# A change to a kernel

A Trainium2 kernel in raw Bass. Each change is traced through the code before it is run; then its result is given, and at the end why.

## The inputs

From the reference program:

~~~python
D_MODEL = 1024
BATCH = 1
SEQ = 256
DEPTH = 2
CHUNK = 64
Q_BLOCK = 128
ROPE_THETA = 10000.0
NORM_EPS = 1e-6
N_EVEN = (DEPTH + 1) // 2
N_ODD = DEPTH // 2
A_HEADS = D_MODEL // 128
A_HEAD_DIM = 64
A_LEFT_CHUNKS = 8
A_BAND = (A_LEFT_CHUNKS + 1) * CHUNK
A_MAX_REL = 256
A_WIDTH = A_HEADS * A_HEAD_DIM
B_HEADS = D_MODEL // 128
B_NOPE_DIM = 64
B_ROPE_DIM = 32
B_V_DIM = 64
B_Q_LORA = D_MODEL // 4
B_KV_LORA = D_MODEL // 8
B_WIDTH = B_HEADS * B_V_DIM
EVEN_IN = 3 * A_WIDTH + B_Q_LORA + B_KV_LORA + B_ROPE_DIM
EVEN_MIX = A_WIDTH + B_WIDTH
C_HEAD_DIM = 64
C_HEADS = D_MODEL // (2 * C_HEAD_DIM)
C_WIDTH = C_HEADS * 2 * C_HEAD_DIM
FF_DENSE = 2816
N_EXPERTS = 8
TOP_K = 2
FF_EXPERT = 3584
kernel_name = "hybrid_chunk_causal_relpos_mla_diffattn_moe"
_drawn_inputs = setup_inputs
def setup_inputs(seed: int = 0) -> dict:
    key = jax.random.key(seed)
    ks = iter(jax.random.split(key, 32))
    f32 = jnp.float32
    def w(shape, fan_in):
        return jax.random.normal(next(ks), shape, f32) * (fan_in ** -0.5)
    def gain(shape):
        return 1.0 + 0.02 * jax.random.normal(next(ks), shape, f32)
    x = jax.random.normal(next(ks), (BATCH, SEQ, D_MODEL), f32)
    offset = jax.random.randint(next(ks), (BATCH, 1), 0, 16, dtype=jnp.int32) * CHUNK
    positions = (offset + jnp.arange(SEQ, dtype=jnp.int32)[None, :]).astype(jnp.int32)
    return {
        "x": x,
        "positions": positions,
        "mix_norm_g": gain((DEPTH, D_MODEL)),
        "ffn_norm_g": gain((DEPTH, D_MODEL)),
        "w_in_even": w((N_EVEN, D_MODEL, EVEN_IN), D_MODEL),
        "rel_bias_a": 0.5 * jax.random.normal(next(ks), (N_EVEN, A_HEADS, 2 * A_MAX_REL + 1), f32),
        "q_norm_b": gain((N_EVEN, B_Q_LORA)),
        "w_uq_b": w((N_EVEN, B_Q_LORA, B_HEADS * (B_NOPE_DIM + B_ROPE_DIM)), B_Q_LORA),
        "kv_norm_b": gain((N_EVEN, B_KV_LORA)),
        "w_ukv_b": w((N_EVEN, B_KV_LORA, B_HEADS * (B_NOPE_DIM + B_V_DIM)), B_KV_LORA),
        "w_out_even": w((N_EVEN, EVEN_MIX, D_MODEL), EVEN_MIX),
        "w_in_odd": w((N_ODD, D_MODEL, 3 * C_WIDTH), D_MODEL),
        "lambda_q1": 0.1 * jax.random.normal(next(ks), (N_ODD, C_HEAD_DIM), f32),
        "lambda_k1": 0.1 * jax.random.normal(next(ks), (N_ODD, C_HEAD_DIM), f32),
        "lambda_q2": 0.1 * jax.random.normal(next(ks), (N_ODD, C_HEAD_DIM), f32),
        "lambda_k2": 0.1 * jax.random.normal(next(ks), (N_ODD, C_HEAD_DIM), f32),
        "subln_g": gain((N_ODD, 2 * C_HEAD_DIM)),
        "w_out_odd": w((N_ODD, C_WIDTH, D_MODEL), C_WIDTH),
        "w_gu_dense": w((N_EVEN, D_MODEL, 2 * FF_DENSE), D_MODEL),
        "w_down_dense": w((N_EVEN, FF_DENSE, D_MODEL), FF_DENSE),
        "w_router": w((N_ODD, D_MODEL, N_EXPERTS), D_MODEL),
        "w_gu_moe": w((N_ODD, N_EXPERTS, D_MODEL, 2 * FF_EXPERT), D_MODEL),
        "w_down_moe": w((N_ODD, N_EXPERTS, FF_EXPERT, D_MODEL), FF_EXPERT),
        "final_norm_g": gain((D_MODEL,)),
    }
def setup_inputs(seed=0):
    import zlib
    import numpy as np
    out = dict(_drawn_inputs(seed))
    spreads = {}
    factors = {'q_norm_b': 6.061, 'lambda_q2': 8.0, 'subln_g': 2.889, 'final_norm_g': 2.889}
    for name, (base, spread) in spreads.items():
        noise = np.random.default_rng([zlib.crc32(name.encode()), seed]).standard_normal(out[name].shape)
        drawn = base * np.exp(spread * noise) if base else spread * noise
        out[name] = __import__('jax').numpy.asarray(drawn.astype(out[name].dtype))
    for name, factor in factors.items():
        out[name] = (out[name] * factor).astype(out[name].dtype)
    return out
~~~

## The kernel

This version passes the check below. Parts that the changes do not touch are left out, as marked.

~~~python
import concourse.bass as bass
from concourse import mybir
from contextlib import ExitStack
import numpy as np
P = 128
D = 1024
S = 256
TT = S // P
KB = D // P
EVEN_IN = 1952
A_HEADS, A_DH, A_REL = 8, 64, 513
B_HEADS, B_NOPE, B_ROPE, B_V = 8, 64, 32, 64
# ... lines 13 to 16 left out
N_EXP, FF_EXP = 8, 3584
EPS = 1e-6
NEG = -1.0e30
A_SCALE = A_DH ** -0.5
B_SCALE = B_QK ** -0.5
C_SCALE = C_DH ** -0.5
LAMBDA_INIT = 0.8 - 0.6 * float(np.exp(-0.3))
# ... lines 24 to 31 stand in the diff
T_FFN = 14
N_FULL = FF_DENSE // CH
T_IN1 = T_FFN + 6 * N_FULL + 3
T_OUT1 = T_IN1 + 12
T_MOE = T_OUT1 + 4
# ... lines 37 to 39 left out
TWO_PI = 2 * float(np.pi)
# ... lines 41 to 43 left out
def build(nc, a):
    F, R, I32 = mybir.dt.float32, mybir.dt.float32r, mybir.dt.int32
    ALU, ACT, AX = mybir.AluOpType, mybir.ActivationFunctionType, mybir.AxisListType
# ... lines 47 to 58 left out
    with ctx:
        def sb(name, shape, dt=F, where=ctx):
            return where.enter_context(nc.sbuf_tensor(name, shape, dt))
# ... lines 62 to 64 left out
        whi = [sb(f"whi{i}", [P, 2048], R) for i in range(SPLIT)]
        wlo = [sb(f"wlo{i}", [P, 2048], R) for i in range(SPLIT)]
        h = sb("h", [P, TT, D])
        gain_rows = sb("gain_rows", [4 * KB, P])
        gT = sb("gT", [P, 4 * KB])
        ident_r = sb("ident_r", [P, P], R)
        mask_r = sb("mask_r", [P, 64], R)
        consts = sb("consts_sb", [P, C_COLS])
        small_g = sb("small_g", [P, B_QL + B_KVL + C_DV])
        lam_in = sb("lam_in", [P, 4, C_DH])
        xn = sb("xn", [P, TT, D])
# ... lines 76 to 82 left out
        ms = sb("ms", [P, 32])
        rstd = sb("rstd", [P, 32])
        lam = sb("lam", [P, 8])
        mx = sb("mx", [P, 24, 4])
        nmx = sb("nmx", [P, 24, 4])
# ... lines 88 to 95 stand in the diff
        iota = consts[:, C_IOTA:C_IOTA + P]
# ... lines 97 to 102 stand in the diff
            xhi = sb("xhi", [P, KB, S], R, reuse)
            xlo = sb("xlo", [P, KB, S], R, reuse)
        with ExitStack() as reuse:
            qT = sb("qT", [P, KB, S], F, reuse)
            kT = sb("kT", [P, KB, S], F, reuse)
        hold = ctx.enter_context(nc.sbuf_tensor("hold_x", [P, 2 * KB * S], F))
        with ExitStack() as reuse:
# ... lines 110 to 113 left out
            qA = [sb(f"qA{i}", [P, 4, S], R, reuse) for i in range(2)]
            kA = [sb(f"kA{i}", [P, 4, S], R, reuse) for i in range(2)]
            bias = sb("bias", [P, A_HEADS, S], F, reuse)
            with ExitStack() as again:
                lat = sb("lat", [P, TT, B_QL + B_KVL], F, again)
                lhi = sb("lhi", [P, 3, S], R, again)
                llo = sb("llo", [P, 3, S], R, again)
# ... lines 121 to 130 left out
        with ExitStack() as reuse:
            vC = sb("vC", [P, TT, D], F, reuse)
            rotated = sb("rotated", [P, TT, D], F, reuse)
            qC = [sb(f"qC{i}", [P, KB, S], R, reuse) for i in range(2)]
            kC = [sb(f"kC{i}", [P, KB, S], R, reuse) for i in range(2)]
# ... lines 136 to 142 left out
        with ExitStack() as reuse:
            gain = [sb(f"gain{i}", [P, D], F, reuse) for i in range(2)]
            thi = sb("thi", [P, TT, D], R, reuse)
            tlo = sb("tlo", [P, TT, D], R, reuse)
            xghi = sb("xghi", [P, KB, P], R, reuse)
            xglo = sb("xglo", [P, KB, P], R, reuse)
            act_e = sb("act_e", [P, CH], F, reuse)
            hid_e = sb("hid_e", [P, CH], F, reuse)
            hehi = sb("hehi", [P, 4, P], R, reuse)
            helo = sb("helo", [P, 4, P], R, reuse)
            yhi = sb("yhi", [P, D], R, reuse)
            ylo = sb("ylo", [P, D], R, reuse)
            sel = sb("sel", [P, TT, P], R, reuse)
            selT = sb("selT", [P, S], R, reuse)
# ... lines 157 to 163 stand in the diff
            chosen = sb("chosen", [P, TT, 12], F, reuse)
            slot = sb("slot", [P, TT, 12], F, reuse)
            gate = sb("gate", [P, TT, 12], F, reuse)
            order = sb("order", [P, 16], F, reuse)
            order_i = sb("order_i", [P, 16], I32, reuse)
        ps = ctx.enter_context(nc.psum_tensor("ps", [P, 8, CH], F))
# ... lines 170 to 179 left out
        s_hiT, s_loT = sem("left_hi_ready"), sem("left_lo_ready")
        s_dve, s_pool, s_const = sem("vector_step"), sem("pool_step"), sem("exponent_set")
# ... lines 182 to 192 left out
        s_logT, s_logS = sem("logitsT_full"), sem("logitsT_ready")
        s_wr, s_log, s_dlt, s_ex, s_cho, s_rank, s_order = [sem(n) for n in (
            "router_split", "logits_full", "second_minus_first", "second_exp", "choice_ready", "ranks_full", "passes_ready")]
        s_tok, s_tlo = sem("tokens_hi"), sem("tokens_split")
# ... lines 197 to 202 left out
        s_fin, s_out = sem("final_normed"), sem("stored")
        use, uses, fulls = {}, [0] * 8, [0] * 8
        def plan(key, bank, counted=True):
            use[key] = (bank, fulls[bank], uses[bank])
            fulls[bank] += 1
# ... lines 208 to 214 stand in the diff
        def plan_heads(name, groups):
            for g in range(groups):
                plan((name, g), 4 + g % 2)
        UNITS0, UNITS = A_HEADS + B_HEADS, A_HEADS + B_HEADS + C_HEADS
        plan_left(0)
        plan_columns("in0", 3, 0)
        plan_columns("in0", 0, 1)
        plan("lat0", 4, counted=False)
        plan("lat1", 5, counted=False)
# ... lines 224 to 265 left out
        LEFT = {0: 4, 1: 10, 2: 14, 3: 18, 5: 22}
# ... lines 267 to 273 left out
        def _(sp):
# ... lines 275 to 343 left out
            sp.wait_ge(s_order, 1)
# ... lines 345 to 349 left out
            for t in range(TT):
                sp.dma_start(a["out"][0, t * P:(t + 1) * P, :], xn[:, t, :]).then_inc(s_out, 16)
            sp.wait_ge(s_out, 16 * TT)
        @block.scalar
        def _(act):
            done = [0]
            act.dma_start(consts[:], a["consts"]).then_inc(s_consts, 16)
# ... lines 357 to 363 left out
            with nc.allow_non_contiguous_dma(reason="256 positions, the router's short rows"):
                act.dma_start(pos_i[:], a["positions"].rearrange("a (t p) -> p (a t)", p=P)).then_inc(s_pos, 16)
                act.dma_start(wr[:], a["w_router"][0].rearrange("(k p) n -> p k n", p=P)).then_inc(s_wr_in, 16)
            def split(n):
# ... lines 368 to 371 left out
                nc.scalar.activation(whi[n % SPLIT][:, 0:w], raw[n % RAW][:, 0:w], ACT.Copy).then_inc(s_hi, 1)
            def upto(n):
                while done[0] <= n:
                    split(done[0])
                    done[0] += 1
# ... lines 377 to 380 left out
            def left_hi(stage, groups=range(4)):
                for g in groups:
                    wait_full(act, ("left", stage, g))
# ... lines 384 to 390 left out
                    nc.scalar.activation(xhi[:, 2 * g:2 * g + 2, :], bank(("left", stage, g)).rearrange(
                        "p (k s) -> p k s", k=2), ACT.Copy).then_inc(s_hiT, 1)
# ... lines 393 to 397 left out
            def heads_hi(name, dst, groups):
                for g in range(groups):
                    wait_full(act, (name, g))
                    nc.scalar.activation(dst[:, 2 * g:2 * g + 2, :].rearrange("p k s -> p (k s)"), bank((name, g)),
                                         ACT.Copy).then_inc(s_qkhi, 1)
            act.wait_ge(s_consts, 16)
            nc.scalar.activation(ident_r[:], ident, ACT.Copy)
            nc.scalar.activation(mask_r[:], mask, ACT.Copy).then_inc(s_fr, 1)
# ... lines 406 to 434 left out
            nc.scalar.activation(lhi[:, 0:2, :], bank("lat0").rearrange("p (k s) -> p k s", k=2), ACT.Copy).then_inc(s_hiT, 1)
            wait_full(act, "lat1")
            nc.scalar.activation(lhi[:, 2, :], bank("lat1")[:, 0:S], ACT.Copy).then_inc(s_hiT, 1)
# ... lines 438 to 484 left out
            def probs_out(u, dst):
# ... lines 486 to 488 left out
                nc.scalar.activation(dst[u % 2][:, :], ps[:, 4 + u % 2, 0:384], ACT.Copy).then_inc(s_pT, 1)
            def left1_hi(groups):
                for g in groups:
                    act.wait_ge(s_mix, 4 * g + 4)
                    nc.scalar.activation(xhi[:, 2 * g:2 * g + 2, :].rearrange("p k s -> p (k s)"),
                                         xn[:, g // 2, g % 2 * CH:(g % 2 + 1) * CH], ACT.Copy).then_inc(s_hiT, 1)
# ... lines 495 to 510 left out
            def hid_hi(j, k=4):
                act.wait_ge(f_t, j + 1)
                nc.scalar.activation(hidhi[:, 0:k, :], ps[:, 4:6, :].rearrange("p b (k s) -> p (b k) s", k=2)[:, 0:k, :],
                                     ACT.Copy).then_inc(f_hhi, 1)
# ... lines 515 to 518 left out
            with act.Fori(1, N_FULL) as j:
                def split_next(r):
# ... lines 521 to 523 left out
                    nc.scalar.activation(whi[n % SPLIT][:, :], raw[n % RAW][:, :], ACT.Copy).then_inc(s_hi, 1)
# ... lines 525 to 538 left out
            upto(T_LAST + 5)
            hid_hi(LAST, 2)
            upto(T_LAST + 6)
            left_hi(3)
            squares(MIX1)
# ... lines 544 to 550 stand in the diff
            act.wait_ge(s_used, T_IN1 + 10)
            act.wait_ge(s_rstd, RSTD[MIX1])
            for t in range(TT):
                copy_out(("in1", 4, t), vC[:, t, 0:CH], scale=scale_of(MIX1, t))
            heads_hi("kC", kC[0], 4)
# ... lines 556 to 559 left out
            upto(T_OUT1 + 2)
            exponentials(UNITS0)
            for i in range(C_HEADS + 1):
# ... lines 563 to 567 left out
                if i:
# ... lines 569 to 572 left out
                    for t in range(TT):
                        col = SUBLN + C_HEADS * t + hd
                        last = nc.scalar.activation(junk[:, t, :], xn[:, t, hd * C_DV:(hd + 1) * C_DV], ACT.Square,
                                                    accum_out=ssq[:, col:col + 1])
                    last.then_inc(s_sqc, 1)
                if i >= 4:
                    nc.scalar.activation(xhi[:, i - 4, :], ps[:, 6 + (u - 1) % 2, S:2 * S], ACT.Copy).then_inc(c_hi, 1)
            for i, n in enumerate((2, 1)):
                act.wait_ge(c_t, i + 1)
                nc.scalar.activation(xhi[:, C_HEADS - 3 + 2 * i:C_HEADS - 3 + 2 * i + n, :].rearrange("p k s -> p (k s)"),
# ... lines 583 to 595 stand in the diff
                act.wait_ge(m_x, p + 1)
                nc.scalar.activation(xghi[:], ps[:, 6:8, :].rearrange("p b (k s) -> p (b k) s", k=4),
                                     ACT.Copy).then_inc(m_xhi, 1)
            def output_hi(p):
                act.wait_ge(m_auxr, p + 1)
                act.wait_ge(s_used, p * M_TILES + (T_MOE + M_TILES))
                nc.scalar.activation(yhi[:], ps[:, 3:5, :].rearrange("p b n -> p (b n)"), ACT.Copy,
                                     scale=gslot[:, 0:1]).then_inc(m_yhi, 1)
            def expert_pass(p, first):
                def split_tile(i, turns=0):
                    n = T_MOE + i
                    act.wait_ge(s_raw[n % RAW], p * (16 * M_CH) + turns * 16 + raw_count(n))
                    act.wait_ge(s_used, p * M_TILES + turns * 6 + (n - SPLIT + 1))
                    nc.scalar.activation(whi[n % SPLIT][:, :], raw[n % RAW][:, :], ACT.Copy).then_inc(s_hi, 1)
                def silu_e():
                    nc.scalar.activation(act_e[:], ps[:, 0, :], ACT.Silu).then_inc(m_act, 1)
                def hid_hi_e(j):
                    act.wait_ge(m_t, p * M_CH + j + 1)
                    nc.scalar.activation(hehi[:], ps[:, 2, :].rearrange("p (k s) -> p k s", k=4),
                                         ACT.Copy).then_inc(m_thi, 1)
# ... lines 616 to 620 left out
                act.wait_ge(s_used, p * M_TILES + (T_MOE + 2))
# ... lines 622 to 624 left out
                with act.Fori(1, M_CH) as j:
                    split_tile(6, turns=j - 1)
                    split_tile(7, turns=j - 1)
                    act.wait_ge(s_used, p * M_TILES + j * 6 + T_MOE)
# ... lines 629 to 637 left out
            act.wait_ge(s_order, 1)
# ... lines 639 to 645 left out
        def _(pool):
            steps = [0]
            def step(i):
                i.then_inc(s_pool, 1)
                steps[0] += 1
            def settle():
                pool.wait_ge(s_pool, steps[0])
# ... lines 653 to 662 left out
            pool.tensor_tensor(bias[0:64, :, 0:64], bias[0:64, :, 0:64],
                               spread(mask[0:64, :], [64, A_HEADS, 64], 1), ALU.add).then_inc(s_bias, 1)
# ... lines 665 to 688 left out
            for t in range(TT):
                x1, x2 = qB[:, t, :, 64:80], qB[:, t, :, 80:96]
                c, s = [spread(trig[:, i, t, 0:16], [P, B_HEADS, 16], 1) for i in (2, 3)]
                for i, (x, y) in enumerate(((x1, c), (x2, s), (x1, s), (x2, c))):
                    step(pool.tensor_tensor(ropeQ[:, i, :, :], x, y, ALU.mult))
                settle()
                pool.tensor_tensor(x1, ropeQ[:, 0, :, :], ropeQ[:, 1, :, :], ALU.subtract).then_inc(s_rope, 1)
                pool.tensor_tensor(x2, ropeQ[:, 2, :, :], ropeQ[:, 3, :, :], ALU.add).then_inc(s_rope, 1)
# ... lines 697 to 699 left out
            pool.wait_ge(s_rstd, 4)
            for table in (cc, ss):
                for t in range(TT):
                    pool.tensor_scalar(table[:, t, :], table[:, t, :], rstd[:, 2 * MIX1 + t:2 * MIX1 + t + 1], None,
                                       ALU.mult).then_inc(s_tab, 1)
# ... lines 705 to 710 stand in the diff
            done, steps = [0], [0]
            def step(i):
                i.then_inc(s_dve, 1)
                steps[0] += 1
            def settle():
                dve.wait_ge(s_dve, steps[0])
            def upto(n):
                while done[0] <= n:
                    m = done[0]
                    dve.wait_ge(s_hi, m + 1)
                    w = width_of(m)
                    dve.tensor_tensor(wlo[m % SPLIT][:, 0:w], raw[m % RAW][:, 0:w], whi[m % SPLIT][:, 0:w].bitcast(F),
                                      ALU.subtract).then_inc(s_lo, 1)
                    done[0] += 1
            def mean(c0, n, width, stride=1):
                cols = slice(c0, c0 + (n - 1) * stride + 1, stride)
                return dve.tensor_scalar(ms[:, cols], ssq[:, cols],
                                         1.0 / width, EPS, ALU.mult, ALU.add)
# ... lines 729 to 731 left out
            def norm(k, gains, done_sem):
                dve.wait_ge(s_rstd, RSTD[k])
                dve.wait_ge(s_gain[gains], 16)
                for t in range(TT):
                    dve.scalar_tensor_tensor(xn[:, t, :], h[:, t, :], rstd[:, 2 * k + t:2 * k + t + 1], gain[gains][:, :],
                                             ALU.mult, ALU.mult).then_inc(done_sem, 1)
            def left_lo(stage, groups=range(4)):
                for g in groups:
                    dve.wait_ge(s_hiT, LEFT[stage] - 3 + g)
                    key = ("left", stage, g)
                    if stage in GAIN:
# ... lines 743 to 746 left out
                        last.then_inc(s_loT, 1)
                        continue
                    dve.tensor_tensor(xlo[:, 2 * g:2 * g + 2, :], bank(key).rearrange("p (k s) -> p k s", k=2),
                                      xhi[:, 2 * g:2 * g + 2, :].bitcast(F), ALU.subtract).then_inc(s_loT, 1)
            def heads_lo(name, dst, groups, first):
                for g in range(groups):
                    dve.wait_ge(s_qkhi, first + g + 1)
                    dve.tensor_tensor(dst[1][:, 2 * g:2 * g + 2, :].rearrange("p k s -> p (k s)"), bank((name, g)),
                                      dst[0][:, 2 * g:2 * g + 2, :].rearrange("p k s -> p (k s)").bitcast(F),
                                      ALU.subtract).then_inc(free[use[(name, g)][0]], 1)
            def add_columns(stage, c):
                for t in range(TT):
                    part = h[:, t, c * CH:(c + 1) * CH]
                    dve.tensor_tensor(part, part, bank((stage, c, t)), ALU.add).then_inc(s_res, 1)
            dve.wait_ge(s_gfull, 1)
            dve.tensor_copy(gT[:], ps[:, 0, 0:4 * KB]).then_inc(s_gT, 1)
# ... lines 763 to 786 left out
            dve.tensor_scalar(trig[:, 1, :, :], trig[:, 1, :, :], -1.0, TWO_PI / 4, ALU.mult, ALU.add).then_inc(s_trig, 1)
# ... lines 788 to 793 left out
            for t in range(TT):
                for i, (c0, c1) in enumerate(((0, B_QL), (B_QL, B_QL + B_KVL))):
                    col = LAT + 2 * t + i
                    dve.scalar_tensor_tensor(lat[:, t, c0:c1], proj[:, t, 1536 + c0:1536 + c1], rstd[:, col:col + 1],
                                             small_g[:, c0:c1], ALU.mult, ALU.mult).then_inc(s_lat, 1)
            upto(5)
            dve.wait_ge(s_hiT, 5)
            dve.tensor_tensor(llo[:, 0:2, :], bank("lat0").rearrange("p (k s) -> p k s", k=2), lhi[:, 0:2, :].bitcast(F),
                              ALU.subtract).then_inc(s_loT, 1)
            dve.wait_ge(s_hiT, 6)
            dve.tensor_tensor(llo[:, 2, :], bank("lat1")[:, 0:S], lhi[:, 2, :].bitcast(F), ALU.subtract).then_inc(s_loT, 1)
            step(dve.tensor_scalar(g_sub, g_sub, 1.0 - LAMBDA_INIT, None, ALU.mult))
            dve.wait_ge(s_lam_in, 64)
            for i in range(2):
                last = dve.tensor_tensor_reduce(out=lam_in[:, 2 * i, :], in0=lam_in[:, 2 * i, :], in1=lam_in[:, 2 * i + 1, :],
                                                scale=1.0, scalar=0.0, op0=ALU.mult, op1=ALU.add, accum_out=lam[:, i:i + 1])
            last.then_inc(s_lam, 1)
            upto(9)
            heads_lo("qA", qA, 2, 0)
            heads_lo("kA", kA, 2, 2)
            upto(11)
            for g in range(4):
                key = ("kB", g)
# ... lines 817 to 823 stand in the diff
                if u < A_HEADS:
                    if u >= 2:
                        dve.wait_ge(s_exp, u - 1)
                    for (c0, c1) in ((0, 128), (128, 384)):
                        n = c1 - c0
                        step(dve.scalar_tensor_tensor(biased[u % 2][:, c0:c1], ps[:, 2 * (u % 2), c0:c1], A_SCALE,
                                                      bias[:, u, n - 1::-1], ALU.mult, ALU.add))
                    settle()
                maps = 1 if u < UNITS0 else 2
                for m in range(maps):
                    for t, (c0, c1) in enumerate(((0, 128), (128, 384))):
                        col = 2 * m + t
                        src = biased[u % 2][:, c0:c1] if u < A_HEADS else ps[:, 2 * (u % 2) + m, c0:c1]
                        step(dve.reduce_max(mx[:, u, col:col + 1], src, AX.X))
                settle()
                scale = 1.0 if u < A_HEADS else B_SCALE if u < UNITS0 else C_SCALE
                dve.tensor_scalar(nmx[:, u, 0:2 * maps], mx[:, u, 0:2 * maps], -scale, None, ALU.mult).then_inc(s_nm, 1)
            def over_sum(u):
                dve.wait_ge(s_exp, u + 1)
                step(dve.reciprocal(rden[:, u, 0:2], den[:, u, 0:2]))
                settle()
                for t, (c0, c1) in enumerate(((0, 128), (128, 384))):
                    last = dve.tensor_scalar(probs[u % 2][:, c0:c1], probs[u % 2][:, c0:c1], rden[:, u, t:t + 1], None, ALU.mult)
                last.then_inc(s_prn, 1)
            def left1_lo(groups):
                for g in groups:
                    dve.wait_ge(s_hiT, LEFT[1] - 3 + g)
                    dve.tensor_tensor(xlo[:, 2 * g:2 * g + 2, :].rearrange("p k s -> p (k s)"),
                                      xn[:, g // 2, g % 2 * CH:(g % 2 + 1) * CH],
                                      xhi[:, 2 * g:2 * g + 2, :].rearrange("p k s -> p (k s)").bitcast(F),
                                      ALU.subtract).then_inc(s_loT, 1)
# ... lines 855 to 860 stand in the diff
                if u + 2 < UNITS0:
                    maxima(u + 2)
                if u == UNITS0 - 1:
                    left1_lo((0, 1, 2))
                dve.wait_ge(s_of, u + 1)
                rows, at = slice(64 * (u % 2), 64 * (u % 2) + 64), u // 2 % 4 * S
                dve.tensor_copy(xn[rows, u // 8, at:at + S], ps[rows, 6 + u % 2, 0:S]).then_inc(s_mix, 1)
# ... lines 868 to 877 left out
            def hidden(j, width=CH):
                dve.wait_ge(f_act, j + 1)
                for t in range(TT):
                    last = dve.scalar_tensor_tensor(hid[:, t, 0:width], ps[:, 2 + t, 0:width],
                                                    rstd[:, 2 * FFN0 + t:2 * FFN0 + t + 1], act_g[:, t, 0:width],
                                                    ALU.mult, ALU.mult)
                last.then_inc(f_h, 1)
            def hid_lo(j, k=4):
                dve.wait_ge(f_hhi, j + 1)
                dve.tensor_tensor(hidlo[:, 0:k, :], ps[:, 4:6, :].rearrange("p b (k s) -> p (b k) s", k=2)[:, 0:k, :],
                                  hidhi[:, 0:k, :].bitcast(F), ALU.subtract).then_inc(f_ht, 1)
            def add_down(t, half):
                part = h[:, t, half * CH:(half + 1) * CH]
                dve.tensor_tensor(part, part, ps[:, 6 + t, :], ALU.add).then_inc(f_add, 1)
# ... lines 892 to 894 left out
            with dve.Fori(1, N_FULL) as j:
                def split_next(r):
                    n = T_FFN + 4 + r
                    dve.wait_ge(s_hi, (j - 1) * 6 + (n + 1))
                    dve.tensor_tensor(wlo[n % SPLIT][:, :], raw[n % RAW][:, :], whi[n % SPLIT][:, :].bitcast(F),
                                      ALU.subtract).then_inc(s_lo, 1)
# ... lines 901 to 941 left out
            for c in range(4):
# ... lines 943 to 947 left out
                for t in range(TT):
# ... lines 949 to 951 left out
                    step(dve.tensor_tensor(r0, x, spread(cc[:, t, :], [P, 8, C_DH], 1), ALU.mult))
                    step(dve.tensor_tensor(r1[:, :, 0:32], x[:, :, 32:64], spread(ss[:, t, 0:32], [P, 8, 32], 1), ALU.mult))
                    dve.tensor_tensor(r1[:, :, 32:64], x[:, :, 0:32], spread(ss[:, t, 32:64], [P, 8, 32], 1),
                                      ALU.mult).then_inc(free[use[key][0]], 1)
                    settle()
                    wait_free(dve, key)
                    dve.tensor_tensor(rotated[:, t, c % 2 * CH:(c % 2 + 1) * CH], rot[0][:, :], rot[1][:, :],
                                      ALU.add).then_inc(s_rot, 1)
# ... lines 960 to 966 stand in the diff
            step(dve.tensor_scalar(lam[:, 5:6], lam[:, 4:5], LAMBDA_INIT, None, ALU.add))
# ... lines 968 to 974 stand in the diff
                settle()
                if u >= UNITS0 + 2:
                    dve.wait_ge(s_ptf, u - 1)
                for t, (c0, c1) in enumerate(((0, 128), (128, 384))):
                    step(dve.tensor_scalar(scaled2[:, c0:c1], probs1[u % 2][:, 1, c0:c1], rden[:, u, 2 + t:3 + t],
                                           lam[:, 5:6], ALU.mult, ALU.mult))
                settle()
                for t, (c0, c1) in enumerate(((0, 128), (128, 384))):
                    last = dve.scalar_tensor_tensor(diff[u % 2][:, c0:c1], probs1[u % 2][:, 0, c0:c1], rden[:, u, t:t + 1],
                                                    scaled2[:, c0:c1], ALU.mult, ALU.subtract)
                last.then_inc(s_diff, 1)
                dve.wait_ge(s_diff, u - UNITS0 + 1)
# ... lines 987 to 992 stand in the diff
                    difference(u + 1)
                if u + 2 < UNITS:
                    maxima(u + 2)
                if 0 <= i - 2 < C_HEADS:
                    hd = i - 2
                    dve.wait_ge(s_rstd, RSTD[MIX1] + 1 + hd)
                    for t in range(TT):
                        head = xn[:, t, hd * C_DV:(hd + 1) * C_DV]
                        col = SUBLN + C_HEADS * t + hd
                        last = dve.scalar_tensor_tensor(head, head, rstd[:, col:col + 1], g_sub, ALU.mult, ALU.mult)
                    last.then_inc(s_sub, 1)
                if u < UNITS:
                    dve.wait_ge(s_of, u + 1)
                    dve.tensor_copy(xn[:, :, i * C_DV:(i + 1) * C_DV],
# ... lines 1007 to 1010 left out
                if 0 <= i - 4 < C_HEADS - 3:
                    dve.wait_ge(c_hi, i - 3)
                    dve.tensor_tensor(xlo[:, i - 4, :], ps[:, 6 + (u - 1) % 2, S:2 * S], xhi[:, i - 4, :].bitcast(F),
                                      ALU.subtract).then_inc(c_lo, 1)
            for i, n in enumerate((2, 1)):
                dve.wait_ge(c_hi, C_HEADS - 2 + i)
                blocks = slice(C_HEADS - 3 + 2 * i, C_HEADS - 3 + 2 * i + n)
                dve.tensor_tensor(xlo[:, blocks, :].rearrange("p k s -> p (k s)"), ps[:, 4 + i, 0:n * S],
                                  xhi[:, blocks, :].rearrange("p k s -> p (k s)").bitcast(F), ALU.subtract).then_inc(c_lo, 1)
            upto(T_OUT1 + 3)
            dve.wait_ge(s_used, T_OUT1 + 2)
# ... lines 1022 to 1041 stand in the diff
                                       ALU.mult))
            settle()
            src = logit
            for i in range(2):
                step(dve.reduce_max(rs[:, 2 * i, :], src[:] if i == 0 else rt[:, 0, :, :], AX.X))
                settle()
                step(dve.tensor_tensor(rt[:, 1, :, :], src[:] if i == 0 else rt[:, 0, :, :], grid(rs[:, 2 * i, :]), ALU.is_equal))
                settle()
                step(dve.tensor_tensor(rt[:, 1, :, :], rt[:, 1, :, :], over_tiles(r8), ALU.mult))
                settle()
                step(dve.reduce_max(rs[:, 2 * i + 1, :], rt[:, 1, :, :], AX.X))
                settle()
                step(dve.tensor_tensor(rt[:, 2 + i, :, :], rt[:, 1, :, :], grid(rs[:, 2 * i + 1, :]), ALU.is_equal))
                settle()
                if i == 0:
                    step(dve.scalar_tensor_tensor(rt[:, 0, :, :], rt[:, 2, :, :], -3.0e38, logit[:], ALU.mult, ALU.add))
                    settle()
            dve.tensor_tensor(rs[:, 4, :], rs[:, 2, :], rs[:, 0, :], ALU.subtract).then_inc(s_dlt, 1)
            dve.tensor_tensor(chosen[:, :, 0:8], rt[:, 2, :, :], rt[:, 3, :, :], ALU.add).then_inc(s_cho, 1)
            dve.wait_ge(s_ex, 1)
            step(dve.tensor_scalar(rs[:, 6, :], rs[:, 5, :], 1.0, None, ALU.add))
            settle()
            step(dve.reciprocal(rs[:, 7, :], rs[:, 6, :]))
            settle()
            step(dve.tensor_tensor(rs[:, 8, :], rs[:, 5, :], rs[:, 7, :], ALU.mult))
            settle()
            step(dve.tensor_tensor(rt[:, 4, :, :], rt[:, 2, :, :], grid(rs[:, 7, :]), ALU.mult))
            step(dve.tensor_tensor(rt[:, 5, :, :], rt[:, 3, :, :], grid(rs[:, 8, :]), ALU.mult))
            settle()
            step(dve.tensor_tensor(gate[:, :, 0:8], rt[:, 4, :, :], rt[:, 5, :, :], ALU.add))
            def select(p):
                dve.tensor_copy(gcur[:], gate[:, :, ds(p, 1)].rearrange("p t o -> p (t o)"))
                for t in range(TT):
# ... lines 1075 to 1111 stand in the diff
                                  ALU.subtract).then_inc(m_xlo, 1)
            def output_lo(p):
                dve.wait_ge(m_yhi, p + 1)
                dve.wait_ge(m_auxr, p + 1)
                dve.scalar_tensor_tensor(ylo[:], ps[:, 3:5, :].rearrange("p b n -> p (b n)"), gslot[:, 0:1],
                                         yhi[:].bitcast(F), ALU.mult, ALU.subtract).then_inc(m_ylo, 1)
            def add_back(p, t):
                for half in range(2):
                    dve.wait_ge(m_acc, p * 4 + (2 * t + half + 1))
                    part = h[:, t, half * CH:(half + 1) * CH]
                    dve.tensor_tensor(part, part, ps[:, 6 + half, :], ALU.add).then_inc(m_add, 1)
            def expert_pass(p, first):
                def split_tile(i, turns=0):
                    n = T_MOE + i
                    dve.wait_ge(s_hi, p * M_TILES + turns * 6 + (n + 1))
                    dve.tensor_tensor(wlo[n % SPLIT][:, :], raw[n % RAW][:, :], whi[n % SPLIT][:, :].bitcast(F),
                                      ALU.subtract).then_inc(s_lo, 1)
                def hidden_e(j):
                    dve.wait_ge(m_act, p * M_CH + j + 1)
                    dve.tensor_tensor(hid_e[:], act_e[:], ps[:, 1, :], ALU.mult).then_inc(m_h, 1)
                def hid_lo_e(j):
                    dve.wait_ge(m_thi, p * M_CH + j + 1)
                    dve.tensor_tensor(helo[:], ps[:, 2, :].rearrange("p (k s) -> p k s", k=4), hehi[:].bitcast(F),
                                      ALU.subtract).then_inc(m_tr, 1)
# ... lines 1136 to 1144 left out
                dve.wait_ge(s_used, p * M_TILES + (T_MOE + 4))
# ... lines 1146 to 1152 left out
                with dve.Fori(1, M_CH) as j:
# ... lines 1154 to 1157 left out
                    split_tile(9, j - 1)
                    dve.wait_ge(s_used, p * M_TILES + j * 6 + (T_MOE + 2))
                    hidden_e(j)
                    split_tile(10, j - 1)
                    split_tile(11, j - 1)
# ... lines 1163 to 1169 stand in the diff
            output_lo(passes - 1)
            for i in range(4):
                dve.wait_ge(last_acc, i + 1)
                part = h[:, i // 2, i % 2 * CH:(i % 2 + 1) * CH]
                dve.tensor_tensor(part, part, ps[:, 6 + i % 2, :], ALU.add).then_inc(last_add, 1)
# ... lines 1175 to 1177 left out
        def _(pe):
            def three(out, left, right, start, stop):
                for i, (l, r) in enumerate(((0, 0), (0, 1), (1, 0))):
                    last = pe.matmul(out, left[l], right[r], start=start and i == 0, stop=stop and i == 2)
                return last
# ... lines 1183 to 1187 left out
            def halves(stage):
                return s_loT, LEFT[stage] - 2, LEFT[stage]
            def all_read(counts):
                for b, n in enumerate(counts):
                    if n:
                        pe.wait_ge(free[b], n)
            def transposes(key, blocks):
                acquire(key)
                for i, src in enumerate(blocks):
                    m = src.shape[1]
                    last = pe.transpose(ps[0:m, use[key][0], i * P:(i + 1) * P], src, ident)
                last.then_inc(full[use[key][0]], 1)
            def left_operand(stage, src, source=None, counts=()):
# ... lines 1201 to 1209 stand in the diff
                    last.then_inc(full[use[key][0]], 1)
            def columns(stage, c, n, width=CH, left=None, between=None):
                for t in range(TT):
                    acquire((stage, c, t))
                for b in range(2):
                    if b and between:
                        between()
                    if left:
                        pe.wait_ge(left[0], left[1 + b])
                    pe.wait_ge(s_lo, n + b + 1)
                    w = tile(n + b, 4, width)
                    for t in range(TT):
                        for k in range(4):
                            kb = 4 * b + k
                            last = three(bank((stage, c, t))[:, 0:width],
                                         [x[:, kb, t * P:(t + 1) * P] for x in (xhi, xlo)],
                                         [x[:, k, :] for x in w], kb == 0, kb == KB - 1)
# ... lines 1227 to 1229 left out
            pe.transpose(ps[:, 0, 0:4 * KB], gain_rows[:, :], ident[0:4 * KB, 0:4 * KB]).then_inc(s_gfull, 1)
# ... lines 1231 to 1239 left out
            pe.wait_ge(s_loT, 6)
# ... lines 1241 to 1355 left out
            for r in range(4):
                if r < 2:
                    pe.wait_ge(s_loT, LEFT[2] - 2 + 2 * r)
# ... lines 1359 to 1410 left out
            for c in range(6):
                columns("in1", c, T_IN1 + 2 * c, left=None if c else halves(3))
# ... lines 1413 to 1428 left out
                headT(C_HEADS - 2, 4, S).then_inc(c_t, 1)
                headT(C_HEADS - 1, 5, 0).then_inc(c_t, 1)
            for c in range(2):
                if c == 0:
                    columns("out1", c, T_OUT1, left=(c_lo, C_HEADS // 2, C_HEADS - 1), between=last_heads)
# ... lines 1434 to 1448 stand in the diff
            pe.matmul(ps[:, 1, 8:16], ones, chosen[:, 0, 0:8], start=True, stop=False)
            pe.matmul(ps[:, 1, 8:16], tri, chosen[:, 1, 0:8], start=False, stop=True)
            pe.matmul(ps[:, 1, 16:24], ones, chosen[:, 0, 0:8], start=True, stop=False)
            pe.matmul(ps[:, 1, 16:24], ones, chosen[:, 1, 0:8], start=False, stop=True).then_inc(s_rank, 1)
            def gather(p):
                pe.wait_ge(m_sel, p + 1)
                for k in range(KB):
                    for t in range(TT):
                        for i, x in enumerate((thi, tlo)):
# ... lines 1458 to 1460 left out
            def scatter(p, t):
                for half in range(2):
                    if t:
                        pe.wait_ge(m_add, p * 4 + (half + 1))
                    for n, y in enumerate((yhi, ylo)):
# ... lines 1466 to 1468 left out
            def expert_pass(p, first):
                def ready(i, turns=0):
                    pe.wait_ge(s_lo, p * M_TILES + turns * 6 + (T_MOE + i + 1))
# ... lines 1472 to 1524 left out
            pe.wait_ge(s_tlo, TT)
            gather(0)
            expert_pass(0, True)
            pe.wait_ge(s_order, 1)
# ... lines 1529 to 1532 left out
            for i in range(4):
                if i >= 2:
                    pe.wait_ge(last_add, i - 1)
                for n, y in enumerate((yhi, ylo)):
# ... lines 1537 to 1542 left out
def constants():
    c = np.zeros((P, C_COLS), np.float32)
    c[:, C_ID:C_ID + P] = np.eye(P)
    c[:, C_TRI:C_TRI + P] = np.triu(np.ones((P, P)), 1)
    c[:, C_ONES:C_ONES + P] = 1.0
    c[:, C_IOTA:C_IOTA + P] = np.arange(P)
    c[0:64, C_MASK:C_MASK + 64] = NEG
    at = C_FREQ
    for dim in (B_ROPE, C_DH):
        power = np.power(np.float32(10000.0), np.arange(0, dim, 2, dtype=np.float32) / np.float32(dim))
        c[:, at:at + dim // 2] = np.float32(1.0) / power
# ... lines 1554 to 1559 stand in the diff
    from concourse.bass_utils import run_bass_kernel_spmd
    nc = bacc.Bacc("TRN2", target_bir_lowering=False, num_devices=1)
    arrays, aps = {}, {}
    for name in _INS:
        arrays[name] = np.ascontiguousarray(inputs[name])
    arrays["consts"] = constants()
# ... lines 1566 to 1571 left out
~~~

## The check

Each version is built for the chip and then run in the instruction-level simulator with its race detector on. The run must end, and the outputs must be finite and agree with the reference within bounds. A version can fail by a data race, a semaphore race, a deadlock, NaN or inf, wrong values, a read of memory that it has not written, or a refusal by the build. The simulator fills memory that was never written with NaN and refuses most reads of bytes that still belong to an earlier tile.

## Change 1, to the kernel above

~~~diff
--- before.py
+++ after.py
@@ -24,8 +24,8 @@
 CH = 512
 MAX_PASS = N_EXP + 3
 C_ID, C_TRI, C_ONES, C_IOTA = 0, 128, 256, 384
-C_MASK, C_FREQ, C_E8, C_R8 = 512, 576, 624, 632
-C_COLS = 640
+C_MASK, C_FREQ, C_E8, C_R8, C_FOLD = 512, 576, 624, 632, 640
+C_COLS = 648
 N_FREQ = 48
 RAW, SPLIT = 6, 3
 T_IN0, T_UQ, T_UKV, T_IN0V, T_OUT0 = 0, 6, 7, 8, 10
@@ -88,8 +88,7 @@
         den = sb("den", [P, 24, 4])
         rden = sb("rden", [P, 24, 4])
         wr = sb("wr", [P, KB, N_EXP])
-        wrhi = sb("wrhi", [P, KB, N_EXP], R)
-        wrlo = sb("wrlo", [P, KB, N_EXP], R)
+        wr2 = sb("wr2", [P, KB, 2 * N_EXP], R)
         ident = consts[:, C_ID:C_ID + P]
         tri = consts[:, C_TRI:C_TRI + P]
         ones = consts[:, C_ONES:C_ONES + P]
@@ -97,6 +96,7 @@
         mask = consts[:, C_MASK:C_MASK + 64]
         e8 = consts[:, C_E8:C_E8 + 8]
         r8 = consts[:, C_R8:C_R8 + 8]
+        fold = consts[0:2 * N_EXP, C_FOLD:C_FOLD + 8]
         gq, gkv = small_g[:, 0:B_QL], small_g[:, B_QL:B_QL + B_KVL]
         g_sub = small_g[:, B_QL + B_KVL:]
         with ExitStack() as reuse:
@@ -157,7 +157,7 @@
             gcur = sb("gcur", [P, TT], F, reuse)
             gslot = sb("gslot", [P, 1], F, reuse)
             logit = sb("logit", [P, TT, 8], F, reuse)
-            logT = sb("logT", [N_EXP, S], F, reuse)
+            logT = sb("logT", [2 * N_EXP, S], F, reuse)
             rt = sb("rt", [P, 16, TT, 8], F, reuse)
             rs = sb("rs", [P, 16, TT], F, reuse)
             scan = sb("scan", [P, 4, 16], F, reuse)
@@ -208,7 +208,7 @@
             uses[bank] += counted
         def plan_left(stage):
             for g in range(4):
-                plan(("left", stage, g), 4 + g % 2, counted=False)
+                plan(("left", stage, g), 4 + g, counted=False)
         def plan_columns(stage, c, pair):
             for t in range(TT):
                 plan((stage, c, t), 2 * pair + t, counted=stage[:3] != "out")
@@ -544,7 +544,7 @@
             act.wait_ge(s_lam, 1)
             nc.scalar.activation(lam[:, 2:4], lam[:, 0:2], ACT.Exp).then_inc(s_lam, 1)
             act.wait_ge(s_wr_in, 16)
-            nc.scalar.activation(wrhi[:], wr[:], ACT.Copy).then_inc(s_wr, 1)
+            nc.scalar.activation(wr2[:, :, 0:N_EXP], wr[:], ACT.Copy).then_inc(s_wr, 1)
             upto(T_IN1 + 7)
             heads_hi("qC", qC[0], 4)
             upto(T_IN1 + 11)
@@ -583,13 +583,14 @@
                                      ps[:, 4 + i, 0:n * S], ACT.Copy).then_inc(c_hi, 1)
             act.dma_start(gain[0][:], a["ffn_norm_g"][1:2, :].to_broadcast([P, D])).then_inc(s_gain[0], 16)
             act.dma_start(gain[1][:], a["final_norm_g"].rearrange("(a n) -> a n", a=1).to_broadcast([P, D])).then_inc(s_gain[1], 16)
-            upto(T_MOE)
+            upto(T_MOE - 1)
             left_hi(5)
             squares(FFN1)
-            upto(T_MOE + 2)
+            upto(T_MOE)
             for t in range(TT):
                 act.wait_ge(s_xn, t + 1)
                 nc.scalar.activation(thi[:, t, :], xn[:, t, :], ACT.Copy).then_inc(s_tok, 1)
+            upto(T_MOE + 2)
             act.wait_ge(s_dlt, 1)
             nc.scalar.activation(rs[:, 5, :], rs[:, 4, :], ACT.Exp).then_inc(s_ex, 1)
             def gathered_hi(p):
@@ -705,6 +706,9 @@
             for hd in range(C_HEADS):
                 rsqrt(5 + hd, SUBLN + hd, TT, C_HEADS)
             rsqrt(5 + C_HEADS, 2 * FFN1, 2)
+            for t in range(TT):
+                pool.wait_ge(s_tok, t + 1)
+                pool.tensor_tensor(tlo[:, t, :], xn[:, t, :], thi[:, t, :].bitcast(F), ALU.subtract).then_inc(s_tlo, 1)
             rsqrt(6 + C_HEADS, 2 * FINAL, 2)
         @block.vector
         def _(dve):
@@ -817,7 +821,6 @@
                 wait_full(dve, key)
                 dve.tensor_copy(kT[0:B_QK, 2 * g:2 * g + 2, :].rearrange("p k s -> p (k s)"),
                                 ps[0:B_QK, use[key][0], :]).then_inc(free[use[key][0]], 1)
-            upto(12)
             dve.wait_ge(s_bias, 1)
             def maxima(u):
                 dve.wait_ge(s_sc, u + 1)
@@ -855,6 +858,7 @@
             maxima(0)
             maxima(1)
             over_sum(0)
+            upto(12)
             for u in range(UNITS0):
                 if u + 1 < UNITS0:
                     over_sum(u + 1)
@@ -960,7 +964,7 @@
                     dve.wait_ge(s_rot, 2 * c + t + 1)
                 if c == 1:
                     dve.wait_ge(s_wr, 1)
-                    dve.tensor_tensor(wrlo[:], wr[:], wrhi[:].bitcast(F), ALU.subtract).then_inc(s_wr, 1)
+                    dve.tensor_tensor(wr2[:, :, N_EXP:], wr[:], wr2[:, :, 0:N_EXP].bitcast(F), ALU.subtract).then_inc(s_wr, 1)
             dve.wait_ge(s_lam, 2)
             step(dve.tensor_tensor(lam[:, 4:5], lam[:, 2:3], lam[:, 3:4], ALU.subtract))
             settle()
@@ -968,7 +972,6 @@
             settle()
             upto(T_IN1 + 11)
             heads_lo("kC", kC, 4, 8)
-            upto(T_OUT1 + 2)
             def difference(u):
                 dve.wait_ge(s_exp, u + 1)
                 step(dve.reciprocal(rden[:, u, :], den[:, u, :]))
@@ -987,6 +990,7 @@
             maxima(UNITS0)
             maxima(UNITS0 + 1)
             difference(UNITS0)
+            upto(T_OUT1 + 2)
             for i in range(C_HEADS + 2):
                 u = UNITS0 + i
                 if u + 1 < UNITS:
@@ -1022,20 +1026,15 @@
             add_columns("out1", 0)
             dve.wait_ge(s_used, T_OUT1 + 4)
             add_columns("out1", 1)
-            upto(T_MOE)
             left_lo(5)
             rstd_of(FFN1)
-            upto(T_MOE + 2)
             norm(FFN1, 0, s_xn)
-            for t in range(TT):
-                dve.wait_ge(s_tok, t + 1)
-                dve.tensor_tensor(tlo[:, t, :], xn[:, t, :], thi[:, t, :].bitcast(F), ALU.subtract).then_inc(s_tlo, 1)
             def grid(x):
                 return spread(x, [P, TT, 8], 2)
             def over_tiles(x):
                 return spread(x, [P, TT, 8], 1)
             dve.wait_ge(s_logT, 1)
-            dve.tensor_copy(logT[:], ps[0:N_EXP, 0, 0:S]).then_inc(s_logS, 1)
+            dve.tensor_copy(logT[:], ps[0:2 * N_EXP, 0, 0:S]).then_inc(s_logS, 1)
             dve.wait_ge(s_log, 1)
             for t in range(TT):
                 step(dve.tensor_scalar(logit[:, t, :], ps[:, 0, S + 8 * t:S + 8 * t + 8], rstd[:, 2 * FFN1 + t:2 * FFN1 + t + 1], None,
@@ -1075,37 +1074,11 @@
                     last = dve.tensor_scalar(sel[:, t, :], iota, slot[:, t, ds(p, 1)], chosen[:, t, ds(p, 1)],
                                              ALU.is_equal, ALU.mult)
                 last.then_inc(m_sel, 1)
-            step(dve.memset(scan[:], 0.0))
-            for table in (chosen, slot, gate):
-                step(dve.memset(table[:, :, MAX_PASS:], 0.0))
             dve.wait_ge(s_rank, 1)
             step(dve.tensor_copy(slot[:, :, 0:8], ps[:, 1, 0:16].rearrange("p (t e) -> p t e", t=TT)))
             settle()
             select(0)
-            step(dve.tensor_scalar(scan[:, 0, 8:16], ps[:, 1, 16:24], float(P), None, ALU.is_gt))
-            settle()
-            for i, shift in enumerate((1, 2, 4)):
-                step(dve.tensor_tensor(scan[:, i + 1, 8:16], scan[:, i, 8:16], scan[:, i, 8 - shift:16 - shift], ALU.add))
-                settle()
-            step(dve.tensor_copy(order[:, 0:8], e8))
-            step(dve.memset(order[:, 11:15], 0.0))
-            step(dve.tensor_scalar(order[:, 15:16], scan[:, 3, 15:16], float(N_EXP), None, ALU.add))
-            for q in range(MAX_PASS - N_EXP):
-                step(dve.scalar_tensor_tensor(rt[:, 6, 0, :], scan[:, 3, 8:16], q + 1.0, scan[:, 0, 8:16], ALU.is_equal, ALU.mult))
-                settle()
-                step(dve.tensor_tensor(rt[:, 6, 1, :], rt[:, 6, 0, :], e8, ALU.mult))
-                for i, table in enumerate((chosen, slot, gate)):
-                    step(dve.tensor_tensor(rt[:, 7 + i, :, :], table[:, :, 0:8], over_tiles(rt[:, 6, 0, :]), ALU.mult))
-                settle()
-                step(dve.reduce_sum(order[:, 8 + q:9 + q], rt[:, 6, 1, :], AX.X))
-                step(dve.reduce_sum(chosen[:, :, 8 + q], rt[:, 7, :, :], AX.X))
-                step(dve.reduce_sum(rs[:, 9, :], rt[:, 8, :, :], AX.X))
-                step(dve.reduce_sum(gate[:, :, 8 + q], rt[:, 9, :, :], AX.X))
-                settle()
-                step(dve.tensor_scalar(slot[:, :, 8 + q], rs[:, 9, :], -float(P), None, ALU.add))
-            settle()
-            dve.tensor_copy(order_i[:], order[:]).then_inc(s_order, 1)
-            dve.wait_ge(s_order, 1)
+            upto(T_MOE + 2)
             def gathered_lo(p):
                 dve.wait_ge(m_xhi, p + 1)
                 dve.tensor_tensor(xglo[:], ps[:, 6:8, :].rearrange("p b (k s) -> p (b k) s", k=4), xghi[:].bitcast(F),
@@ -1163,7 +1136,34 @@
                 hid_lo_e(M_CH - 1)
                 gathered_lo(p + 1)
             gathered_lo(0)
+            step(dve.memset(scan[:], 0.0))
+            for table in (chosen, slot, gate):
+                step(dve.memset(table[:, :, MAX_PASS:], 0.0))
+            step(dve.tensor_scalar(scan[:, 0, 8:16], ps[:, 1, 16:24], float(P), None, ALU.is_gt))
+            settle()
+            for i, shift in enumerate((1, 2, 4)):
+                step(dve.tensor_tensor(scan[:, i + 1, 8:16], scan[:, i, 8:16], scan[:, i, 8 - shift:16 - shift], ALU.add))
+                settle()
+            step(dve.tensor_copy(order[:, 0:8], e8))
+            step(dve.memset(order[:, 11:15], 0.0))
+            step(dve.tensor_scalar(order[:, 15:16], scan[:, 3, 15:16], float(N_EXP), None, ALU.add))
+            for q in range(MAX_PASS - N_EXP):
+                step(dve.scalar_tensor_tensor(rt[:, 6, 0, :], scan[:, 3, 8:16], q + 1.0, scan[:, 0, 8:16], ALU.is_equal, ALU.mult))
+                settle()
+                step(dve.tensor_tensor(rt[:, 6, 1, :], rt[:, 6, 0, :], e8, ALU.mult))
+                for i, table in enumerate((chosen, slot, gate)):
+                    step(dve.tensor_tensor(rt[:, 7 + i, :, :], table[:, :, 0:8], over_tiles(rt[:, 6, 0, :]), ALU.mult))
+                settle()
+                step(dve.reduce_sum(order[:, 8 + q:9 + q], rt[:, 6, 1, :], AX.X))
+                step(dve.reduce_sum(chosen[:, :, 8 + q], rt[:, 7, :, :], AX.X))
+                step(dve.reduce_sum(rs[:, 9, :], rt[:, 8, :, :], AX.X))
+                step(dve.reduce_sum(gate[:, :, 8 + q], rt[:, 9, :, :], AX.X))
+                settle()
+                step(dve.tensor_scalar(slot[:, :, 8 + q], rs[:, 9, :], -float(P), None, ALU.add))
+            settle()
+            dve.tensor_copy(order_i[:], order[:]).then_inc(s_order, 1)
             expert_pass(0, True)
+            dve.wait_ge(s_order, 1)
             passes = dve.value_load(order_i[0:1, 15:16], min_val=N_EXP, max_val=MAX_PASS)
             with dve.Fori(1, passes) as p:
                 expert_pass(p, False)
@@ -1201,9 +1201,6 @@
                 for g in range(4):
                     if g % 2 == 0 and counts:
                         pe.wait_ge(source, counts[g // 2])
-                    prior = LEFT[stage] - 4 + g - 2
-                    if g >= 2:
-                        pe.wait_ge(s_loT, prior + 1)
                     key = ("left", stage, g)
                     for i, (k, t) in enumerate(((2 * g, 0), (2 * g, 1), (2 * g + 1, 0), (2 * g + 1, 1))):
                         last = pe.transpose(ps[:, use[key][0], i * P:(i + 1) * P], src[:, t, k * P:(k + 1) * P], ident)
@@ -1434,15 +1431,17 @@
                 else:
                     columns("out1", c, T_OUT1 + 2)
             left_operand(5, h, s_res, (6, 8))
-            pe.wait_ge(s_loT, LEFT[5])
             pe.wait_ge(s_wr, 2)
             for k in range(KB):
-                last = three(ps[0:N_EXP, 0, 0:S], [wrhi[:, k, :], wrlo[:, k, :]], [x[:, k, :] for x in (xhi, xlo)],
-                             k == 0, k == KB - 1)
+                if k % 2 == 0:
+                    pe.wait_ge(s_loT, LEFT[5] - 3 + k // 2)
+                for i, x in enumerate((xhi, xlo)):
+                    last = pe.matmul(ps[0:2 * N_EXP, 0, 0:S], wr2[:, k, :], x[:, k, :], start=k == 0 and i == 0,
+                                     stop=k == KB - 1 and i == 1)
             last.then_inc(s_logT, 1)
             pe.wait_ge(s_logS, 1)
             for t in range(TT):
-                last = pe.transpose(ps[:, 0, S + 8 * t:S + 8 * t + 8], logT[:, t * P:(t + 1) * P], ident[0:N_EXP, 0:N_EXP])
+                last = pe.matmul(ps[:, 0, S + 8 * t:S + 8 * t + 8], logT[:, t * P:(t + 1) * P], fold, start=True, stop=True)
             last.then_inc(s_log, 1)
             pe.wait_ge(s_cho, 1)
             pe.matmul(ps[:, 1, 0:8], tri, chosen[:, 0, 0:8], start=True, stop=True)
@@ -1554,6 +1553,7 @@
         at += dim // 2
     c[:, C_E8:C_E8 + 8] = np.arange(8)
     c[:, C_R8:C_R8 + 8] = 8 - np.arange(8)
+    c[0:2 * N_EXP, C_FOLD:C_FOLD + 8] = np.concatenate([np.eye(N_EXP), np.eye(N_EXP)])
     return c
 def kernel(**inputs):
     import concourse.bacc as bacc
~~~

### Trace

1. Hunks in order.
   - Constants: `C_FOLD` = 640, `C_COLS` = 648.
   - `wrhi`/`wrlo` become `wr2`; a `fold` view of `consts` is added.
   - `logT` grows from 8 to 16 partitions.
   - `plan_left`: banks 4..7 instead of 4, 5.
   - ACT writes `wr2[:, :, 0:N_EXP]`, and its splits of tiles T_MOE..T_MOE+2 move around `left_hi(5)` and the `thi` copies.
   - Pool takes over `tlo` and `s_tlo`.
   - DVE: `upto(12)` and `upto(T_OUT1 + 2)` move later; the `wr2` low half; `upto(T_MOE)` removed; 16-row `logT`; the scan/order block moves from before `gathered_lo(0)` to after it, with the `s_order` wait after `expert_pass(0, True)`; `upto(T_MOE + 2)` sits after `select(0)`.
   - PE: bank waits removed in `left_operand`, router matmuls with 16 columns, fold matmul instead of a transpose.
   - `constants()` fills the fold columns.

2. Space. `wr2` is 8·16·4 = 512 bytes, the same as the two 256-byte tensors. `logT` keeps 1024 bytes per partition. `consts` grows by 32 bytes. The total cannot be formed from the printed lines, and the growth is small.

3. Banks 4..7 without the `s_loT` wait: is a bank rewritten before its old readers finish? Stage 5 groups 2 and 3 write banks 6 and 7. Their earlier readers include the `xlo[:, i - 4, :]` subtractions, counted in `c_lo`, and `columns("out1", 0, ...)` waits `c_lo` to `C_HEADS - 1` = 7, which is 5 + 2 and so all of them. For stage 3, banks 6 and 7 are last read by `add_down`; groups 2 and 3 need the right half of `h`, but the call's counts are left out. Stage 2 follows out0, whose left operand follows every `s_mix` copy. Nothing printed breaks. The length of the `full` list is left out; `[0] * 8` fits eight banks.

4. Router product. `wr2[:, k, :]` is [128, 16] against [128, 256], so `ps[0:16, 0, 0:256]` holds the high product in rows 0-7 and the low product in rows 8-15. `start` holds only at k=0, i=0; `stop` at k=7, i=1. Waits run k=0: `s_loT` >= 19, k=2: 20, k=4: 21, k=6: 22; group g of `left_lo(5)` raises it to 19+g. Bank 0 was read by the out1 additions, and `left_operand(5, h, s_res, (6, 8))` waits for 8 before group 2, hence for all of them. `pe.wait_ge(s_wr, 2)` covers both halves of `wr2`.

5. Fold. `logT[:, t*128:(t+1)*128]` is [16, 128] and `fold` is [16, 8], both from partition 0, giving [128, 8] with rows e and e+8 summed. The t=1 `start` clears written-bits over bank 0, but the Trainium skill's PSUM page says that data stays, and nothing is added to that data afterwards. `s_logS` orders the DVE read of columns 0:256 before these writes. Values are right.

6. `tlo` on Pool. `pool.wait_ge(s_tok, t + 1)` follows ACT's `act.wait_ge(s_xn, t + 1)`, so `xn` and `thi` are ready. All operands are in SBUF. PE waits `s_tlo` >= 2. Pool needs nothing later than FFN1's rstd, which precedes the norm, so there is no cycle.

7. Moved splits. DVE reaches `upto(12)` after `over_sum(0)`. In the earlier order ACT had to split tile 12 before it could exponentiate, so `s_hi` 13 still arrives. For T_OUT1+2, ACT's `upto(T_OUT1 + 2)` precedes `exponentials(UNITS0)`. For T_MOE..T_MOE+2, ACT needs `s_xn` (raised before) and not `s_dlt`. No deadlock.

8. The moved scan block: do its inputs survive the move? It reads `ps[:, 1, 16:24]` in `dve.tensor_scalar(scan[:, 0, 8:16], ps[:, 1, 16:24], float(P), None, ALU.is_gt)`. Those bytes are PE's expert counts, published by `s_rank`. Before, DVE read them before `gathered_lo(0)`; now it reads them after. Bank 1 is reused: `dve.tensor_tensor(hid_e[:], act_e[:], ps[:, 1, :], ALU.mult)` shows that the up product of every expert chunk lands there, so PE overwrites bank 1 in `expert_pass(0, True)`.

9. What holds PE back from bank 1 until that read? PE goes `gather(0)`, then `expert_pass(0, True)`; its `s_order` wait comes only after the pass. The pass consumes `xghi`/`xglo`, released by `m_xlo`, which `gathered_lo(0)` raises just ahead of the scan block. Weights come through `ready(i)`: `s_lo` >= T_MOE + i + 1. DVE's new `upto(T_MOE + 2)` already raised `s_lo` to T_MOE+3, so tiles 0, 1 and 2 are open. ACT waits `s_used` T_MOE+2 ahead of the first chunk and DVE waits T_MOE+4, which fits gate = tiles 0, 1 (bank 0) and up = tiles 2, 3 (bank 1). Tile 2's matmuls into bank 1 thus need nothing that DVE does after the read. PE's pass body is left out, but it is unchanged, and no printed semaphore is raised between the read and the pass: the block increments only `s_dve`, and `s_order` at its end. The old order supplied the edge through program order ahead of `m_xlo`, and the move removes it.

10. Timing on one schedule: after `m_xlo`, DVE runs four small memsets and then the read, while PE runs the two gate tiles first. The read probably wins and the values may come out right, yet no semaphore orders the PSUM read against the overwriting write. The PSUM page counts a TensorE write and a VectorE read on one bank and quadrant as a collision hazard to be guarded by semaphore.

11. Second place in the same block: `step(dve.memset(scan[:], 0.0))` and the `scan[:, 0, 8:16]` write now have no `settle()` between them; formerly the one after the slot copy stood there. The overlapping writes on one engine have no wait. Whether the detector objects to this pair cannot be told from the printed lines, but it would be the same class of fault. The later shift adds are settled.

12. Remaining reads of the block: `chosen`, `slot`, `gate` columns 0:8 are complete by then, and columns 8..11 are written before DVE's `expert_pass(0, True)`, where the next selection falls. `order_i` is waited for before `value_load`. SP, ACT and PE wait `s_order` only around the end of pass 0, so no hang.

13. Weighing: the router, fold, Pool and bank changes hold. The unordered read of bank 1 against the up matmuls of pass 0 exists on every schedule as a missing edge, and the unsettled `scan` writes add to it. The forecast is a data race on PSUM bank 1.

Verdict before the run: it fails with a data race (chance of passing: 8 in 100).

### Result

The version failed with a data race.

~~~text
RaceCondition: Single-core race (core 0)
WRITE(scan) without proper synchronization with prior op WRITE(scan) which is DVE instruction #509, but this WRITE is only synchronized with DVE instructions through #504.
Prior Instruction I-2192 : DVE Memset out=[dt.float32@scan_set:[[64, 128], [1, 64]]] mode=Const constant=0  update:S[vector_step]++1
Current Instruction I-2196 : DVE TensorScalarPtr out=[dt.float32@scan_set+8:[[64, 128], [1, 8]]] in=[dt.float32@ps_set+528:[[4096, 128], [1, 8]], 128] op0=AluOpType.is_gt reverse0=False op1=AluOpType.bypass reverse1=False apply_transpose=False is_tensor_scalar_addr=False is_scalar_tensor_tensor=False is_tensor_tensor_scan=False negate_second_output=False  update:S[vector_step]++1
~~~

## Trying a fix

Step 11 found this pair: the prior write, DVE #509, is the whole-tile `scan` memset, while the current `is_gt` write is synchronized only through #504. Steps 8 and 9 name a second missing edge, the bank 1 read; both are mended here.

~~~diff
--- before.py
+++ after.py
@@ -1075,8 +1075,11 @@
                                              ALU.is_equal, ALU.mult)
                 last.then_inc(m_sel, 1)
+            step(dve.memset(scan[:], 0.0))
             dve.wait_ge(s_rank, 1)
             step(dve.tensor_copy(slot[:, :, 0:8], ps[:, 1, 0:16].rearrange("p (t e) -> p t e", t=TT)))
             settle()
+            step(dve.tensor_scalar(scan[:, 0, 8:16], ps[:, 1, 16:24], float(P), None, ALU.is_gt))
             select(0)
+            settle()
             upto(T_MOE + 2)
             def gathered_lo(p):
@@ -1137,8 +1140,6 @@
                 gathered_lo(p + 1)
             gathered_lo(0)
-            step(dve.memset(scan[:], 0.0))
             for table in (chosen, slot, gate):
                 step(dve.memset(table[:, :, MAX_PASS:], 0.0))
-            step(dve.tensor_scalar(scan[:, 0, 8:16], ps[:, 1, 16:24], float(P), None, ALU.is_gt))
             settle()
             for i, shift in enumerate((1, 2, 4)):
~~~

The `settle()` after the slot copy now orders the `scan` memset before the `is_gt` write. The new `settle()` finishes the bank 1 read before `upto(T_MOE + 2)` opens tile 2 and before `gathered_lo(0)` raises `m_xlo`. No space or cross-engine count changes, and the rest of the order block stays moved. The remaining risk is a hidden fault in unprinted parts, such as the bank changes or Pool's `tlo`, so a pass is likely. Chance of passing: 83 in 100.

The patched version passed the check.

The pass confirms that the `scan` pair is cured; no chip ran the patched version. The earlier bank 1 read and the `settle()` before `upto(T_MOE + 2)` were not tested alone, and that edge rests on the trace's reading of PE's left-out pass body. Given up is the move of the `scan` memset and the bank 1 read behind `gathered_lo(0)`; the rest of the block stays moved. The check of the patched version reported no other fault.

## Why change 1 failed

Two overlapping vector writes need a completed wait or an explicit drain between them; that this pair was without proper synchronization comes from the message. In the passing kernel the `settle()` after the copy into `slot` supplied it, and change 1 left that wait behind. The Trainium skill's vector page shows that the automatic DRAIN after every vector op does not make a same-engine read-after-write safe; there, one intervening vector instruction removed the stale read. The pair here is a write after a write with three other memsets between, so harm on a chip from it is unclear, and no chip ran it.

The trace in hindsight. The outcome was reached first by another cause: step 13 rests on "a data race on PSUM bank 1" and only adds the `scan` writes. Step 11 had the reported pair and the lost `settle()` exactly, and the result settles its doubt about the detector.

Steps 8 to 10 are neither confirmed nor refuted: the message names no PSUM pair, and PE's pass body, on which step 9 rests, is left out. The patched version does not have the exposure that they describe, since a `settle()` after the read comes ahead of `upto(T_MOE + 2)`, and `ready(i)` makes PE wait for that tile's `s_lo`. Step 6 is wrong in saying that Pool needs nothing later than FFN1's rstd: Pool waits for `s_tok`, which follows the norm. There is still no cycle, because the norm needs from Pool nothing later than that rstd. Step 12 guesses where the next selection falls. Recounted and correct: 19 for `LEFT[5] - 3`, 7 for `c_lo`, four memsets before the read, 1024 bytes for `logT`.

To carry over. When a block is moved on the vector queue, list each `settle()` that used to fall between its instructions, and check that two overlapping accesses of which at least one is a write, such as a memset and a partial overwrite, still have between them a wait that covers the earlier one, directly or through another engine, or an explicit drain.
